# Closing RMS norm of the last token half: squares split, column sums, row broadcast and the order of the output scaling

A Trainium2 kernel in raw Bass, reviewed for correctness before it was run.

## The reference

~~~python
import math
import jax, jax.numpy as jnp
from jax import lax
import numpy as np
D_MODEL = 1024
BATCH = 1
SEQ = 1024
DEPTH = 2
GRID_W = 64
CTX_LEN = 256
N_MIXERS = 2
MIXER_MLA = 0
MIXER_CONV = 1
N_HEADS = 8
QK_NOPE = 128
QK_ROPE = 64
V_HEAD = 128
Q_LORA = 256
KV_LORA = 128
CONV_W = 3
D_FF = ((8 * D_MODEL + 3 * 256 - 1) // (3 * 256)) * 256
ROPE_THETA = 10000.0
NORM_EPS = 1e-6
Q_BLOCK = 128
ATTN_SCALE = 1.0 / math.sqrt(QK_NOPE + QK_ROPE)
N_MLA_LAYERS = (DEPTH + N_MIXERS - 1) // N_MIXERS
N_CONV_LAYERS = DEPTH // N_MIXERS
kernel_name = "hybrid_mla_shortconv_dit_block"
def rmsnorm(x, w):
    xf = x.astype(jnp.float32)
    y = xf * lax.rsqrt(jnp.mean(xf * xf, axis=-1, keepdims=True) + NORM_EPS)
    return (y * w.astype(jnp.float32)).astype(x.dtype)
def modulate(h, shift, scale):
    return h * (1 + scale) + shift
def axial_angles(n_tok):
    rows = n_tok // GRID_W
    row, col = jnp.meshgrid(jnp.arange(rows), jnp.arange(GRID_W), indexing="ij")
    row = row.reshape(-1).astype(jnp.float32)
    col = col.reshape(-1).astype(jnp.float32)
    n_freq = QK_ROPE // 4
    freqs = ROPE_THETA ** (-jnp.arange(n_freq, dtype=jnp.float32) / n_freq)
    return row[:, None] * freqs, col[:, None] * freqs
def rotate_half(x, ang):
    x1, x2 = jnp.split(x, 2, axis=-1)
    cos, sin = jnp.cos(ang), jnp.sin(ang)
    return jnp.concatenate([x1 * cos - x2 * sin, x2 * cos + x1 * sin], axis=-1)
def axial_rope(x, ang_row, ang_col):
    extra = x.ndim - 3
    shp = (ang_row.shape[0],) + (1,) * extra + (ang_row.shape[1],)
    xr, xc = jnp.split(x.astype(jnp.float32), 2, axis=-1)
    out = jnp.concatenate([rotate_half(xr, ang_row.reshape(shp)),
                           rotate_half(xc, ang_col.reshape(shp))], axis=-1)
    return out.astype(x.dtype)
def mla_qkv(h, w_dq, q_norm, w_uq, w_dkv, kv_norm, w_ukv):
    b, n, _ = h.shape
    q = (rmsnorm(h @ w_dq, q_norm) @ w_uq).reshape(b, n, N_HEADS, QK_NOPE + QK_ROPE)
    kv_a = h @ w_dkv
    kv = (rmsnorm(kv_a[..., :KV_LORA], kv_norm) @ w_ukv).reshape(b, n, N_HEADS, QK_NOPE + V_HEAD)
    return (q[..., :QK_NOPE], q[..., QK_NOPE:],
            kv[..., :QK_NOPE], kv_a[..., KV_LORA:], kv[..., QK_NOPE:])
def attend(q_nope, q_rope, k_nope, k_rope, v):
    s = (jnp.einsum("bqhd,bkhd->bhqk", q_nope, k_nope)
         + jnp.einsum("bqhr,bkr->bhqk", q_rope, k_rope))
    p = jax.nn.softmax(s.astype(jnp.float32) * ATTN_SCALE, axis=-1).astype(v.dtype)
    return jnp.einsum("bhqk,bkhd->bqhd", p, v)
def mla_mixer(h_lat, h_ctx, w_dq, q_norm, w_uq, w_dkv, kv_norm, w_ukv, w_o,
              ang_row, ang_col, with_ctx_out):
    b, n, _ = h_lat.shape
    qn_l, qr_l, kn_l, kr_l, v_l = mla_qkv(h_lat, w_dq, q_norm, w_uq, w_dkv, kv_norm, w_ukv)
    qr_l = axial_rope(qr_l, ang_row, ang_col)
    kr_l = axial_rope(kr_l, ang_row, ang_col)
    qn_c, qr_c, kn_c, kr_c, v_c = mla_qkv(h_ctx, w_dq, q_norm, w_uq, w_dkv, kv_norm, w_ukv)
    k_nope = jnp.concatenate([kn_c, kn_l], axis=1)
    k_rope = jnp.concatenate([kr_c, kr_l], axis=1)
    v = jnp.concatenate([v_c, v_l], axis=1)
    nb = n // Q_BLOCK
    def to_blocks(t):
        return jnp.moveaxis(t.reshape(b, nb, Q_BLOCK, *t.shape[2:]), 1, 0)
    o = lax.map(lambda q: attend(q[0], q[1], k_nope, k_rope, v), (to_blocks(qn_l), to_blocks(qr_l)))
    o = jnp.moveaxis(o, 0, 1).reshape(b, n, N_HEADS * V_HEAD)
    y_lat = o @ w_o
    y_ctx = None
    if with_ctx_out:
        o_c = attend(qn_c, qr_c, kn_c, kr_c, v_c)
        y_ctx = o_c.reshape(b, h_ctx.shape[1], N_HEADS * V_HEAD) @ w_o
    return y_lat, y_ctx
def short_conv(h, w_in, w_conv, w_out):
    b_g, c_g, xv = jnp.split(h @ w_in, 3, axis=-1)
    u = lax.conv_general_dilated(c_g * xv, w_conv[:, None, :], window_strides=(1,),
                                 padding=[(CONV_W // 2, CONV_W // 2)],
                                 dimension_numbers=("NWC", "WIO", "NWC"),
                                 feature_group_count=D_MODEL)
    return (b_g * u) @ w_out
def swiglu(h, w_gate, w_up, w_down):
    return (jax.nn.silu(h @ w_gate) * (h @ w_up)) @ w_down
def setup_inputs(seed: int = 0) -> dict:
    key = jax.random.key(seed)
    ks = jax.random.split(key, 24)
    f32 = jnp.float32
    def nrm(k, shape, scale):
        return jax.random.normal(k, shape, f32) * scale
    def gain(k, shape):
        return 1.0 + 0.02 * jax.random.normal(k, shape, f32)
    d = D_MODEL
    return {
        "x": nrm(ks[0], (BATCH, SEQ, d), 1.0),
        "c": nrm(ks[1], (BATCH, d), 1.0),
        "ctx": nrm(ks[2], (BATCH, CTX_LEN, d), 1.0),
        "c_ctx": nrm(ks[3], (d,), 1.0),
        "ada_w": nrm(ks[4], (DEPTH, d, 6 * d), 0.5 * d ** -0.5),
        "ada_b": nrm(ks[5], (DEPTH, 6 * d), 0.02),
        "norm_mix": gain(ks[6], (DEPTH, d)),
        "norm_ffn": gain(ks[7], (DEPTH, d)),
        "mla_w_dq": nrm(ks[8], (N_MLA_LAYERS, d, Q_LORA), d ** -0.5),
        "mla_q_norm": gain(ks[9], (N_MLA_LAYERS, Q_LORA)),
        "mla_w_uq": nrm(ks[10], (N_MLA_LAYERS, Q_LORA, N_HEADS * (QK_NOPE + QK_ROPE)), Q_LORA ** -0.5),
        "mla_w_dkv": nrm(ks[11], (N_MLA_LAYERS, d, KV_LORA + QK_ROPE), d ** -0.5),
        "mla_kv_norm": gain(ks[12], (N_MLA_LAYERS, KV_LORA)),
        "mla_w_ukv": nrm(ks[13], (N_MLA_LAYERS, KV_LORA, N_HEADS * (QK_NOPE + V_HEAD)), KV_LORA ** -0.5),
        "mla_w_o": nrm(ks[14], (N_MLA_LAYERS, N_HEADS * V_HEAD, d), (N_HEADS * V_HEAD) ** -0.5),
        "conv_w_in": nrm(ks[15], (N_CONV_LAYERS, d, 3 * d), d ** -0.5),
        "conv_w": nrm(ks[16], (N_CONV_LAYERS, CONV_W, d), CONV_W ** -0.5),
        "conv_w_out": nrm(ks[17], (N_CONV_LAYERS, d, d), d ** -0.5),
        "ffn_w_gate": nrm(ks[18], (DEPTH, d, D_FF), d ** -0.5),
        "ffn_w_up": nrm(ks[19], (DEPTH, d, D_FF), d ** -0.5),
        "ffn_w_down": nrm(ks[20], (DEPTH, D_FF, d), D_FF ** -0.5),
        "final_norm": gain(ks[21], (d,)),
    }
def reference(x, c, ctx, c_ctx, ada_w, ada_b, norm_mix, norm_ffn,
              mla_w_dq, mla_q_norm, mla_w_uq, mla_w_dkv, mla_kv_norm, mla_w_ukv, mla_w_o,
              conv_w_in, conv_w, conv_w_out, ffn_w_gate, ffn_w_up, ffn_w_down, final_norm):
    d = D_MODEL
    ang_row, ang_col = axial_angles(x.shape[1])
    silu_c = jax.nn.silu(c)
    silu_cc = jax.nn.silu(c_ctx)
    for i in range(DEPTH):
        mixer = i % N_MIXERS
        j = i // N_MIXERS
        ctx_live = any(k % N_MIXERS == MIXER_MLA for k in range(i + 1, DEPTH))
        sh1, sc1, g1, sh2, sc2, g2 = jnp.split((silu_c @ ada_w[i] + ada_b[i])[:, None, :], 6, axis=-1)
        n_ctx_mod = 6 if ctx_live else (2 if mixer == MIXER_MLA else 0)
        mc = None
        if n_ctx_mod:
            mc = jnp.split(silu_cc @ ada_w[i][:, :n_ctx_mod * d] + ada_b[i][:n_ctx_mod * d], n_ctx_mod)
        h = modulate(rmsnorm(x, norm_mix[i]), sh1, sc1)
        if mixer == MIXER_MLA:
            h_c = modulate(rmsnorm(ctx, norm_mix[i]), mc[0], mc[1])
            y, y_c = mla_mixer(h, h_c, mla_w_dq[j], mla_q_norm[j], mla_w_uq[j], mla_w_dkv[j],
                               mla_kv_norm[j], mla_w_ukv[j], mla_w_o[j], ang_row, ang_col, ctx_live)
        else:
            y = short_conv(h, conv_w_in[j], conv_w[j], conv_w_out[j])
            y_c = None
            if ctx_live:
                h_c = modulate(rmsnorm(ctx, norm_mix[i]), mc[0], mc[1])
                y_c = short_conv(h_c, conv_w_in[j], conv_w[j], conv_w_out[j])
        x = x + g1 * y
        x = x + g2 * swiglu(modulate(rmsnorm(x, norm_ffn[i]), sh2, sc2),
                            ffn_w_gate[i], ffn_w_up[i], ffn_w_down[i])
        if ctx_live:
            ctx = ctx + mc[2] * y_c
            ctx = ctx + mc[5] * swiglu(modulate(rmsnorm(ctx, norm_ffn[i]), mc[3], mc[4]),
                                       ffn_w_gate[i], ffn_w_up[i], ffn_w_down[i])
    return rmsnorm(x, final_norm)
_drawn_inputs = setup_inputs
def setup_inputs(seed=0):
    import zlib
    import numpy as np
    out = dict(_drawn_inputs(seed))
    spreads = {}
    factors = {'ctx': 6.91,
     'norm_mix': 4.946,
     'norm_ffn': 6.331,
     'mla_q_norm': 8.0,
     'mla_kv_norm': 8.0,
     'final_norm': 2.752}
    for name, (base, spread) in spreads.items():
        noise = np.random.default_rng([zlib.crc32(name.encode()), seed]).standard_normal(out[name].shape)
        drawn = base * np.exp(spread * noise) if base else spread * noise
        out[name] = __import__('jax').numpy.asarray(drawn.astype(out[name].dtype))
    for name, factor in factors.items():
        out[name] = (out[name] * factor).astype(out[name].dtype)
    return out
~~~

## The kernel before

This version passed the check below.

Parts that the change does not touch are left out, as marked.

~~~python
from collections import defaultdict
from contextlib import ExitStack
import numpy as np
import concourse.bass as bass
from concourse import mybir
F32 = mybir.dt.float32
F32R = mybir.dt.float32r
ALU = mybir.AluOpType
ACT = mybir.ActivationFunctionType
AX_X = mybir.AxisListType.X
P = 128
D = 1024
T = 1024
TC = 256
TK = T + TC
KD = D // P
HT = 512
HEADS = 8
NOPE, ROPE, VH = 128, 64, 128
QL, KVL = 256, 128
QK = QL // P
FF = 2816
FFN_BLOCKS = FF // (2 * P)
CONV_BLOCKS = D // (2 * P)
EPS = 1e-6
SCALE = float(1.0 / np.sqrt(NOPE + ROPE))
KT = TK // P
HW = 2 * P + P + 2 * P
SHIFT1, SCALE1, GATE1, SHIFT2, SCALE2, GATE2 = range(6)
N_PE_MOD = 2 * KD
N_ATT_MOD = 4 * KD
PRO_TILES = 4
W_KV, W_KR, W_Q0, W_Q1 = range(PRO_TILES)
MASK16 = [(p + 16) % 32 for p in range(32)]
COND = 32
SEL_BANK = (4, 5)
# ... lines 37 to 55 left out
RING_KINDS = ("T", "OH", "B", "W", "R", "Q")
SPLIT_KINDS = {"T", "W", "Q"}
QUERY_STAGE = (("W", 0), ("R", 0), ("R", 1), ("Q", 0), ("Q", 1))
NORM_AT = {4: 0, 8: 1, 12: 2}
MOD_AT = {5: 0, 7: 1}
MOD_LAST = {1: (2, 0), 3: (2, 1), 5: (3, 0), 7: (3, 1)}
PARTS_AT = {6: (0,), 7: (1,), 8: (2,), 9: (3,), 0: (4,), 1: (5, 6), 2: (7,), 3: (8,), 4: (9, 10), 5: (11,)}
EXP_AT = {9: 0, 2: 1, 4: 2, 6: 3}
EARLY_PARTS = 4
# ... lines 65 to 107 left out
PRE_ITEMS = [("HW", -3, 0), ("UV", -3, 0), ("W", -3, 0), ("R", -3, 0), ("Q", -3, 0)]
FIRST_ITEMS = ([item for n in range(9) for item in
# ... lines 110 to 116 left out
QUERY_B_SUM, QUERY_B_ROWS = ("S", 0, 2), ("S", 0, 4)
QUERY_B_DIAG, QUERY_B_LAST = ("M", 0, 0), ("M", 0, 1)
TOK_ORDER = (2, 0, 1)
# ... lines 120 to 123 left out
J_XA, J_CTX, J_XB, J_QA, J_KVC, J_KVA, J_KVB, J_QB, J_MIX = range(9)
# ... lines 125 to 136 left out
AFTER = [(mod_col(0, SHIFT2), 2), (mod_col(1, SHIFT1), 3), (mod_col(1, SHIFT2), 4)]
GATES = [mod_col(0, GATE1), mod_col(0, GATE2), mod_col(1, GATE1), mod_col(1, GATE2)]
A, B = 0, 1
# ... lines 140 to 143 left out
CONV_AT = PRO_TILES + 8 + 6 * FFN_BLOCKS
# ... lines 145 to 168 left out
GATE, UP = 0, 1
WINO = FFN_BLOCKS - 1
KH = KD // 2
PRODUCTS = ((GATE, "A11"), (GATE, "A12"), (UP, "A11"), (UP, "A12"), (GATE, "S2"), (GATE, "S3"), (UP, "S2"),
            (UP, "S3"), (GATE, "S1"), (UP, "S1"), (GATE, "A22"), (UP, "A22"), (GATE, "S4"), (UP, "S4"))
PRODUCTS_END = ((GATE, "A11"), (GATE, "A12"), (UP, "A11"), (UP, "A12"), (GATE, "S2"), (GATE, "S3"), (UP, "S2"),
                (UP, "S3"), (GATE, "A22"), (UP, "A22"), (GATE, "S1"), (UP, "S1"), (GATE, "S4"), (UP, "S4"))
WINO_B = {"A11": "B11", "A12": "B21", "S4": "B22", "A22": "T4", "S1": "T1", "S2": "T2", "S3": "T3"}
SUMS = ("S3", "S1", "S2", "S4")
N_PROD = len(PRODUCTS)
READS = (("C11", GATE), ("C11", UP), ("U2", GATE), ("U3", GATE), ("U2", UP), ("U3", UP), ("U5", GATE), ("C22", GATE),
         ("U5", UP), ("C22", UP), ("C21", GATE), ("C21", UP), ("C12", GATE), ("C12", UP))
READS_END = (("C11", GATE), ("C11", UP), ("U2", GATE), ("U3", GATE), ("U2", UP), ("U3", UP), ("C21", GATE),
             ("C21", UP), ("U5", GATE), ("C22", GATE), ("U5", UP), ("C22", UP), ("C12", GATE), ("C12", UP))
READ_OF = {"C11": "A12", "U2": "S2", "U3": "S3", "C22": "S1", "U5": "S1", "C21": "A22", "C12": "S4"}
LAST_READ = {"A12": "C11", "S2": "U2", "S3": "U3", "S1": "C22", "A22": "C21", "S4": "C12"}
CORNERS = ("C11", "C22", "C21", "C12")
CORNERS_END = ("C11", "C21", "C22", "C12")
CORNER_F = {"C11": 0, "C12": 0, "C21": 1, "C22": 1}
CORNER_HALF = {"C11": 0, "C12": 1, "C21": 0, "C22": 1}
# ... lines 189 to 212 left out
TILES = tile_stream()
TILE_N = {key: n for n, (key, _, _) in enumerate(TILES)}
TILE_SLOT = {key: slot for key, _, slot in TILES}
# ... lines 216 to 218 left out
PJ_CONV = PJ_F0 + 8
PJ_F1 = PJ_CONV + 12 * CONV_BLOCKS
GL_F0 = 16
GL_CONV = GL_F0 + 4 * FFN_BLOCKS
GL_F1 = GL_CONV + 4 * CONV_BLOCKS
UNITS = ((A, 0), (A, 1), (B, 0), (B, 1))
PAIR_A = [(f, k) for k in range(KD - 2) for f in range(2)] + [(f, k) for f in range(2) for k in range(KD - 2, KD)]
PAIR_B = [(0, 0), (0, 1)] + [(f, k - 2 * f) for k in range(2, KD) for f in (1, 0)] + [(1, KD - 2), (1, KD - 1)]
CONV_E = (("c", A, 0), ("x", A, 0), ("b", A, 0), ("c", A, 1), ("x", A, 1), ("b", A, 1),
          ("c", B, 0), ("x", B, 0), ("c", B, 1), ("x", B, 1), ("b", B, 0), ("b", B, 1))
E_AT = {key: n for n, key in enumerate(CONV_E)}
CS_AT = {key: n for n, key in enumerate(key for key in CONV_E if key[0] != "x")}
ZM_AT = {key: n for n, key in enumerate(key for key in CONV_E if key[0] == "x")}
N_F0_MOD = 6 * KD
ROWS_OF = {s: range(6 * s - 6, 6 * s) for s in range(1, WINO - 1)}
CONV_FIRST = (("c", 0), ("x", 0), ("b", 0), ("c", 1), ("x", 1), ("b", 1))
CONV_SLOT = {("c", 0): 0, ("x", 0): 1, ("b", 0): 6, ("c", 1): 2, ("x", 1): 3, ("b", 1): 7}
PASSES = HEADS // 2 - 1
RING_FIRST = len(ring_items(PRE_ITEMS + FIRST_ITEMS))
RING_PASS = len(ring_items([item for gb in range(4) for item in group_script(gb, False)]))
RING_LAST = len(ring_items([item for gb in range(4) for item in group_script(gb, True)]))
LAST_QUERY = RING_FIRST + PASSES * RING_PASS - 1
RING_ALL = RING_FIRST + PASSES * RING_PASS + RING_LAST + 1
PREP = {(1, 1): ("wo", 0), (1, 3): ("wo", 1), (1, 6): ("o", 0, A), (1, 8): ("o", 1, A),
        (2, 1): ("wo", 2), (2, 6): ("o", 2, A), (2, 8): ("o", 3, A),
        (2, 9): ("wo", 3), (3, 3): ("o", 0, B), (3, 4): ("o", 1, B), (3, 5): ("o", 2, B), (3, 6): ("o", 3, B)}
def build(nc, x_t, ctx_t, cc, c_row, ada_pe, ada_rows, vec, consts, rope, head_w, stream, out_t):
# ... lines 246 to 375 left out
    ps = ctx.enter_context(nc.psum_tensor("ps", [P, 8, 512], F32))
    flat = ps[:].rearrange("p b n -> p (b n)")
    def sem(name):
        return ctx.enter_context(nc.semaphore("s_" + name))
# ... lines 380 to 392 left out
    const_set, silu_done, ada_mm, mod_set, mod_p, mod_c, mod_out, mod_used, sv_set = (
        sem(n) for n in "const_set silu_done ada_mm mod_set mod_p mod_c mod_out mod_used sv_set".split())
    sqd, sqa, st_sum, st_sd, st_dg, st_bc, st_rs, n_lo = (
        sem(n) for n in "sqd sqa st_sum st_sd st_dg st_bc st_rs n_lo".split())
    t_hi, t_lo, pj, dn, xe = (sem(n) for n in ("t_hi", "t_lo", "pj", "dn", "xe"))
    kv_sq, q_sq, kr_t, kr_sh, kr_rot, kv_done, kr_done, q_done, tok_t, tok_h, tok_done = (
        sem(n) for n in "kv_sq q_sq kr_t kr_sh kr_rot kv_done kr_done q_done tok_t tok_h tok_done".split())
    hw_h, hw_l, uv_h, uv_l, rg, ra, rd, s_mm, mx, ex, ri, pv, ol_r, ol_l, q_sh, q_rot, q_ready = (
        sem(n) for n in "hw_h hw_l uv_h uv_l rg ra rd s_mm mx ex ri pv ol_r ol_l q_sh q_rot q_ready".split())
    o_h, sil, gm, cs, zm, gl, fin = (sem(n) for n in ("o_h", "sil", "gm", "cs", "zm", "gl", "fin"))
    v = sem("v")
    wait_end = sem("wait_end")
    in_q = [sem(f"in_q{n}") for n in range(4)]
    in_dn = [sem("in_dn0"), sem("in_dn1")]
    op_h, op_l, op_sum, prod = sem("op_h"), sem("op_l"), sem("op_sum"), sem("prod")
    b_sum, b_h, b_l, b_set = sem("b_sum"), sem("b_h"), sem("b_l"), sem("b_set")
    part_1, part_in, corner_act, corner_full, corner_top, dn_h, dn_l = (
        sem(n) for n in "part_1 part_in corner_act corner_full corner_top dn_h dn_l".split())
    in_cv, cv_h, cv_l = [sem(f"in_cv{n}") for n in range(6)], sem("cv_h"), sem("cv_l")
    warmed, sv_ctx, sel_set = sem("warmed"), sem("sv_ctx"), sem("sel_set")
    gp = sem("gp")
    modf_c = sem("modf_c")
    h_mul, h_top = sem("h_mul"), sem("h_top")
    sq_end, fin_a, fin_p = sem("sq_end"), sem("fin_a"), sem("fin_p")
    sq_last = [tmp[0], tmp[1], ab[0], ab[1]]
    HALF = (slice(0, HT), slice(HT, T))
    ALL = slice(None)
    def acc_of(j):
        if j == J_XB:
            return rstd[0]
        if j in (J_MIX + 2, J_MIX + 6):
            return acc_a
        return acc[1 if j in (J_CTX, J_KVC, J_KVB, J_QB) else 0] if j < J_MIX else acc[j % 2]
    def sq_of(j, n):
        return (sq_a if j in (J_MIX + 2, J_MIX + 6) else sq)[n % 2]
    def rstd_of(j):
        if j <= J_XB:
            return rx[j]
        return rstd[1 if j in (J_KVC, J_KVB, J_QB) else 0] if j < J_MIX else rstd[j % 2]
    def squares_home(j, k):
        if j == J_CTX:
            return sq4[k % 4][:, TC * (k // 4):TC * (k // 4 + 1)]
        return sq4[k % 4][:]
    SOURCES = {"a": (x0[0], x0_hi[0], x0_lo[0], HT, 0), "ctx": (ctx_sb, ctx_hi, ctx_lo, TC, KD),
               "b": (x0[1], x0_hi[1], x0_lo[1], HT, 2 * KD)}
    def k_cols(t, first, end, k):
# ... lines 439 to 443 left out
    def mm3(out, w, wi, a, ai, start, stop):
        nc.tensor.matmul(out, w[0][wi], a[0][ai], start=start, stop=False)
        nc.tensor.matmul(out, w[0][wi], a[1][ai], start=False, stop=False)
        return nc.tensor.matmul(out, w[1][wi], a[0][ai], start=False, stop=stop)
# ... lines 448 to 471 left out
    def _(sp):
        C = Counts()
# ... lines 474 to 482 left out
        def x_half_in(half):
            for n in range(2):
                ks = slice(4 * n, 4 * n + 4)
                sp.dma_start(x0[half][:, ks, :], x_view[:, ks, HALF[half]]).then_inc(in_xh[half][n], 16)
        sp.dma_start(ident[:], consts[:, 0:P]).then_inc(in_small, 16)
        sp.dma_start(cc_sb[:].rearrange("p k j -> p (k j)"), cc).then_inc(in_small, 16)
        sp.dma_start(ones[:], consts[:, P:2 * P]).then_inc(in_small, 16)
        sp.dma_start(vecs[:], vec).then_inc(in_small, 16)
        x_view = x_t.rearrange("(k p) t -> p k t", p=P)
# ... lines 492 to 615 left out
    def _(pe):
        C = Counts()
        def job_sum(j):
# ... lines 619 to 622 left out
            elif job_n(j) == D:
                C.add("sqa", KD - 1)
                pe.wait_ge(sqa, C.at("sqa"))
            elif job_n(j) == QL:
                C.add("q_sq", 2)
# ... lines 628 to 633 left out
            if j in (J_KVB, J_QB):
                pe.wait_ge(st_rs, j)
            for t in range(job_cols(j) // P):
                for n, part in enumerate(parts):
# ... lines 638 to 646 left out
        def job_bcast(j):
            pe.wait_ge(st_dg, j + 1)
            if j >= 1:
                pe.wait_ge(st_rs, j)
            for t in range(job_cols(j) // P):
                last = nc.tensor.matmul(ps[:, job_banks(j)[1], t * P:(t + 1) * P], ones[:], diag[:, t, :],
                                        start=True, stop=True)
            last.then_inc(st_bc, 1)
        def ada_rounds(group, bank):
            for part in range(2):
# ... lines 657 to 816 left out
        def value_up(par, final=False):
            bank = ring("OH")
            pe.wait_ge(ol_l, C.at("ol_l", -1) if final else C.at("ol_l"))
            mm3(ps[:, bank, :], uv[par], (ALL, ALL), (olat_hi, olat_lo), (ALL, ALL), True, True).then_inc(rg, 1)
        turned, tiles_done = {}, {}
        def item(kind, gb, k, last_pass=False):
# ... lines 823 to 846 left out
            elif kind == "B":
# ... lines 848 to 852 left out
                nc.tensor.matmul(ps[:, bank, :], ones_r[:], inv_lo[:].rearrange("p j n -> p (j n)"),
                                 start=False, stop=True).then_inc(rg, 1)
            elif kind in ("W", "R", "Q"):
                query_item(kind, k)
# ... lines 857 to 878 left out
        pe.wait_ge(kv_done, 3)
        pe.wait_ge(st_rs, J_KVB + 1)
        pe.wait_ge(ra, C.at("ra"))
        pe.wait_ge(rd, C.at("rd"))
# ... lines 883 to 1012 left out
        def wino_block(s, job_a):
# ... lines 1014 to 1042 left out
            products(s, (UP, "S1"), (GATE, "A22"), (UP, "A22"), (GATE, "S4"), (UP, "S4"))
        def ffn_wino(phase, turn, job_b, job_a):
            inner(phase, A, turn, PAIR_A, (((1, 4), job_sum, job_b), ((1, 5), job_bcast, job_b)))
            inner(phase, B, turn, PAIR_B)
            for s in range(WINO):
                wino_block(s + (0 if phase == "f0" else WINO), job_a)
        def conv(turn, job_b, job_a):
            for blk in range(CONV_BLOCKS):
                first, end = blk == 0, blk == CONV_BLOCKS - 1
                for e, (name, half, f) in enumerate(CONV_E):
# ... lines 1053 to 1062 left out
                    for k in range(KD):
# ... lines 1064 to 1068 left out
                        if first and e == 4 and k == 1:
                            job_bcast(job_b)
                    last.then_inc(pj, 1)
                    if name == "b" and half == B and f == 0:
                        tiles_ready("conv", blk, "out", 1)
                        pe.wait_ge(gl, GL_CONV + 4 * blk + 2)
                        down(D_CONV + 2 * blk, (4, 5), (g_hi, g_lo), HALF[A])
                down_late(D_CONV + 2 * blk + 1, GL_CONV + 4 * blk + 3, job_a if end else None,
                          job_a if end else None)
        for m in range(KD):
            out_part(D_OUT + 1, m)
            if m == 1:
                value_up(1, True)
        pe.wait_ge(ra, RING_ALL)
        for m in range(KD):
            out_part(D_OUT + 2, m)
        for m in range(KD):
            out_part(D_OUT + 3, m)
            if m == 2:
                job_sum(J_MIX)
            if m == 4:
                job_bcast(J_MIX)
        ffn_wino("f0", 0, J_MIX + 1, J_MIX + 2)
        conv(1, J_MIX + 3, J_MIX + 4)
        pe.wait_ge(cs, 8 * CONV_BLOCKS)
        pe.wait_ge(zm, 4 * CONV_BLOCKS)
        ffn_wino("f1", 2, J_MIX + 5, J_MIX + 6)
        C.add("sqa", KD // 2 - 1)
        pe.wait_ge(sqa, C.at("sqa"))
        pe.wait_ge(st_rs, J_MIX + 7)
        for n, src in enumerate((acc[(J_MIX + 7) % 2], *sq_last)):
            if n:
                pe.wait_ge(sq_end, n)
            for t in range(HT // P):
                last = nc.tensor.matmul(ps[:, t, 0:1], src[:, t * P:(t + 1) * P], ones[:, 0:1],
                                        start=n == 0, stop=n == len(sq_last))
        last.then_inc(st_sum, 1)
        pe.wait_ge(st_dg, J_MIX + 8)
        for bank in (4, 5):
            for t in range(HT // P):
                last = nc.tensor.matmul(ps[:, bank, t * P:(t + 1) * P], ones[:], diag[:, t, :], start=True, stop=True)
            last.then_inc(st_bc, 1)
    @block.scalar
    def _(act):
        C = Counts()
        copy = nc.scalar.copy
        def squares(j, m, src, cols):
            if m == 0:
                act.wait_ge(st_sum, j - 1)
                dst = acc_of(j)[:, 0:cols]
            else:
                if C.n["sqa"] >= 2:
                    act.wait_ge(sqa, C.at("sqa", 1))
                C.add("sqa")
                dst = sq_of(j, C.n["sqa"])[:, 0:cols]
            nc.scalar.activation(dst, src, ACT.Square).then_inc(sqd, 1)
        def job_sqrt(j):
            n = job_cols(j) // P
            act.wait_ge(st_sum, j + 1)
            if j >= 1:
                act.wait_ge(st_dg, j)
            nc.scalar.activation(sd[:, 0:n], ps[:, job_banks(j)[0], 0:n], ACT.Sqrt, bias=eps_c[:, 0:1],
                                 scale=1.0 / job_n(j)).then_inc(st_sd, 1)
        def job_out(j):
            act.wait_ge(st_bc, j + 1)
            copy(rstd_of(j)[:, 0:job_cols(j)], ps[:, job_banks(j)[1], 0:job_cols(j)]).then_inc(st_rs, 1)
        def tile_hi(dst, k, *free):
            C.add(f"in_raw{k}", 16)
            act.wait_ge(in_raw[k], C.at(f"in_raw{k}"))
            for sem_value in free:
                act.wait_ge(*sem_value)
            copy(dst, raw[k][:]).then_inc(t_hi, 1)
        def squares_tops(j, of, first=0, end=KD):
            full, hi, _, cols, _ = SOURCES[of]
            for k in range(first, end):
                n = KD * j + k
                act.wait_ge(in_ctx if of == "ctx" else in_xh["ab".index(of)][k // 4], 16)
                if k >= 4 and j != J_CTX:
                    act.wait_ge(sq_mm, n - 3)
                nc.scalar.activation(squares_home(j, k), full[:, k, :], ACT.Square).then_inc(x_sq, 1)
                copy(hi[:, k, :], full[:, k, :]).then_inc(x_top, 1)
        def square_row(j, bank):
            act.wait_ge(sq_mm, KD * (j + 1))
            copy(acc_of(j)[:, 0:job_cols(j)], ps[:, bank, 0:job_cols(j)]).then_inc(sq_row, 1)
        def scaled_tops(of, first, end):
            top, row = (sw_hi, 1) if of == "lat" else (cw_hi, 0)
# ... lines 1155 to 1160 left out
        def ada_row_out(group, bank):
            act.wait_ge(ada_mm, 2 * group + (2 if group else 1))
            copy(ada_row[:, 0:HT], ps[:, bank, :]).then_inc(ada_row_a, 1)
        def kv_squares(j, at, n, of):
            act.wait_ge(kv_t, n)
# ... lines 1166 to 1168 left out
        def q_squares(j):
            act.wait_ge(q_t, 2 if j == J_QA else 4)
            act.wait_ge(st_sum, (J_XA if j == J_QA else J_KVB) + 1)
            nc.scalar.activation(acc_of(j)[:], tmp[0][:], ACT.Square, bias=bias_of(W_Q0, 0), scale=1.0)\
                .then_inc(q_sq, 1)
            nc.scalar.activation(sq[0][:], tmp[1][:], ACT.Square, bias=bias_of(W_Q1, 0), scale=1.0).then_inc(q_sq, 1)
        entries = [0]
        def ring_out(kind, k, gb, par, group_n):
# ... lines 1177 to 1180 left out
            if kind == "W":
                copy(wa_hi[:].rearrange("p k n -> p (k n)"), ps[:, bank, 0:QK * P]).then_inc(ra, 1)
            elif kind == "Q":
                copy(qa[par][0][:, HALF[k]], ps[:, bank, :]).then_inc(ra, 1)
            elif kind == "R":
                if k == 0 and (C.i is not None or C.n["q_ready"]):
                    act.wait_ge(q_ready, C.at("q_ready"))
                if k == 0:
                    C.add("q_ready")
                copy(qsb[k][:], ps[:, bank, :]).then_inc(ra, 1)
            elif kind == "T":
                C.add("pv")
                act.wait_ge(pv, C.at("pv"))
                copy(pt_hi[:, (10 * gb + k) % 4, :], ps[:, bank, :]).then_inc(ra, 1)
            elif kind == "B":
                copy(inv_rows[:], ps[:, bank, :]).then_inc(ra, 1)
            else:
                copy(o[:, group_n, :] if isinstance(group_n, int)
# ... lines 1199 to 1202 left out
        def split_head(n, half):
            copy(o_hi[n // 4, half][:, n % 4, :], o[:, 1 + 2 * n + half, :]).then_inc(o_h, 1)
        def prepare(what, n, half=None):
            if what == "wo":
# ... lines 1207 to 1209 left out
        def head_hi():
            C.add("in_head", 16)
            act.wait_ge(in_head, C.at("in_head"))
            copy(hw_hi[:], hraw[:, 0:HW]).then_inc(hw_h, 1)
        def value_hi(par):
            copy(uv[par][0][:], hraw[:, HW:HW + P]).then_inc(uv_h, 1)
        def exp_tile(gb, j):
            C.add("mx")
# ... lines 1218 to 1237 left out
        def mods_to_place(i):
            C.add("mod_p", 8)
            act.wait_ge(mod_p, C.at("mod_p"))
            copy(cols_of(mods, i * 8 + N_PE_MOD, 8), mod_new[:]).then_inc(mod_out, 1)
            C.add("mod_out")
        act.wait_ge(in_small, 64)
# ... lines 1244 to 1260 left out
        act.wait_ge(bias_mm, 1)
        copy(bias_row[:], ps[:, 4, :]).then_inc(bias_row_set, 1)
        square_row(J_XB, 1)
        item("HW", -3, 0)
# ... lines 1265 to 1322 left out
        def silu_of(phase, blk, unit):
            act.wait_ge(pj, unit_pj(phase, blk, unit) - 1)
            if unit_n(phase, blk, unit) > 2:
                act.wait_ge(gl, (GL_F0 if phase == "f0" else GL_F1) + 4 * blk + unit - 1)
            nc.scalar.activation(ab[unit % 2][:], ps[:, 2 * (unit % 2), :], ACT.Silu).then_inc(sil, 1)
        def h_full_of(turn, k):
            shift, _ = AFTER[turn]
# ... lines 1330 to 1332 left out
            act.wait_ge(b_set, KD * (turn // 2) + k + 1)
            copy(h[0][:, k, HALF[B]], b_full[k // KH][:, k % KH, :]).then_inc(h_top, 1)
        def operand_top(s, n):
            mat, name = products_of(s)[n]
# ... lines 1337 to 1341 left out
            if at >= 4:
                act.wait_ge(prod, at - 3)
            copy(op_hi[:, at % 4, :], operand_a(s, mat, name)).then_inc(op_h, 1)
        def b_top(phase, name):
            act.wait_ge(b_sum, 4 * turn_of(phase) + operand_b_n[name])
            copy(operand_b[name][0], operand_full[name]).then_inc(b_h, 1)
        def corner_gate(s, corner):
            gate = g_full[GATE][:, CORNER_F[corner], HALF[CORNER_HALF[corner]]]
            act.wait_ge(part_in, read_n(s, corner, GATE))
            nc.scalar.activation(gate, gate, ACT.Silu).then_inc(corner_act, 1)
        def corner_split(s, corner):
            f, cols = CORNER_F[corner], HALF[CORNER_HALF[corner]]
            act.wait_ge(corner_full, corner_n(s, corner))
            copy(g_hi[:, f, cols], g_full[UP][:, f, cols]).then_inc(corner_top, 1)
        def part_copy(s, mat):
            act.wait_ge(prod, product_n(s, mat, "A11") + 1)
            if s > 0:
                act.wait_ge(part_in, read_n(s - 1, "C12", mat))
            copy(part_u[mat][:], ps[:, product_bank(s, mat, "A11"), :]).then_inc(part_1, 1)
        def down_top(s, f):
            act.wait_ge(in_dn[f], 16 * (s + 1))
            copy(w_hi[:, 4 + f, :], w_lo_f[:, 4 + f, :]).then_inc(dn_h, 1)
        def wino_block(s, jobs_a):
            phase = "f0" if s < WINO else "f1"
# ... lines 1366 to 1417 left out
        def conv_top(n):
            slot = CONV_SLOT[CONV_FIRST[n]]
            act.wait_ge(in_cv[n], 16)
            act.wait_ge(prod, product_n(WINO - 1, UP, "S2" if n < 2 else "S1") + 1)
            copy(w_hi[:, slot, :], w_lo_f[:, slot, :]).then_inc(cv_h, 1)
        def ffn_wino(phase, turn, d_before, jobs_b, jobs_a):
            s0 = 0 if phase == "f0" else WINO
            job_sqrt(jobs_b)
# ... lines 1426 to 1437 left out
            act.wait_ge(pj, unit_pj(phase, 0, 2))
            silu_of(phase, 0, 3)
            b_top(phase, "T2")
            act.wait_ge(pj, unit_pj(phase, 0, 3))
            b_top(phase, "T3")
            for s in range(s0, s0 + WINO):
                wino_block(s, jobs_a)
        def conv_start(turn, jobs_b):
            d = down_at(WINO - 1) + 3
            for k in range(KD):
                h_top_of(turn, A, k)
                if k in (2, 4, 6):
                    conv_top(1 + k // 2)
                if k >= 5:
                    squares_of(jobs_b, d, k - 5)
            squares_of(jobs_b, d, 3)
            conv_top(5)
            for m in range(4, KD):
                squares_of(jobs_b, d, m)
        def final(jobs_b):
            d = down_at(2 * WINO - 1) + 3
            for m in range(KD // 2):
                squares_of(jobs_b, d, m)
            for m in range(KD // 2, KD):
                act.wait_ge(xe, 8 * d + m + 1)
                nc.scalar.activation(sq_last[m - KD // 2][:], x[:, m, HALF[B]], ACT.Square).then_inc(sq_end, 1)
            act.wait_ge(st_sum, jobs_b + 1)
            nc.scalar.activation(sd[:], ps[:, 0:4, 0], ACT.Sqrt, bias=eps_c[:, 0:1], scale=1.0 / D)\
                .then_inc(st_sd, 1)
            for m in range(KD - 2, KD):
                nc.scalar.mul(x[:, m, HALF[B]], x[:, m, HALF[B]],
                              norm_w[:, 4 * KD + m:4 * KD + m + 1]).then_inc(fin_a, 1)
            act.wait_ge(st_bc, jobs_b + 2)
            copy(rstd[B][:], ps[:, 5, :]).then_inc(st_rs, 1)
        def gate_out(blk, name, half, f):
            act.wait_ge(pj, conv_pj(blk, name, half, f))
            if name == "c":
                if half == B:
                    act.wait_ge(zm, conv_zm(blk, A, f))
                elif blk > 0:
                    act.wait_ge(zm, conv_zm(blk - 1, B, f))
                else:
                    act.wait_ge(gl, GL_CONV)
                dst = ab[f]
            else:
                if half == B:
                    act.wait_ge(gl, GL_CONV + 4 * blk + f + 1)
                elif blk > 0:
                    act.wait_ge(gl, GL_CONV + 4 * (blk - 1) + 2 + f + 1)
                dst = bsb[f]
            copy(dst[:], ps[:, E_AT[name, half, f] % 4, :]).then_inc(cs, 1)
        def conv(turn, jobs_b, jobs_a):
            for blk in range(CONV_BLOCKS):
                first, end = blk == 0, blk == CONV_BLOCKS - 1
                d = D_CONV + 2 * blk
# ... lines 1493 to 1496 left out
                if first:
                    job_sqrt(jobs_b)
                gate_out(blk, "c", A, 1)
                if first:
# ... lines 1501 to 1570 left out
    def _(dve):
        C = Counts()
# ... lines 1573 to 1578 left out
        def job_diag(j):
# ... lines 1580 to 1582 left out
            if j >= 1:
                dve.wait_ge(st_bc, j)
            nc.vector.tensor_tensor(diag[:, 0:n, :], ident[:].unsqueeze(1).broadcast_to([P, n, P]),
                                    rr[:, 0:n].unsqueeze(2).broadcast_to([P, n, P]), ALU.mult).then_inc(st_dg, 1)
# ... lines 1587 to 1620 left out
        def by_rstd(dst, bank, x_job, n_pj):
            n = job_cols(x_job)
            dve.wait_ge(pj, n_pj)
            dve.wait_ge(st_rs, x_job + 1)
            return nc.vector.tensor_tensor(dst, ps[:, bank, 0:n], rx[x_job][:, 0:n], ALU.mult)
        def latents(j, at, of):
            part = kvf[:, at:at + job_cols(j)]
            dve.wait_ge(st_rs, j + 1)
            own(nc.vector.tensor_scalar(part, part, bias_of(W_KV, of), kvn_w, ALU.add, ALU.mult))
            own(nc.vector.tensor_tensor(part, part, rstd_of(j)[:, 0:job_cols(j)], ALU.mult))
# ... lines 1631 to 1649 left out
        def queries(j, half, parts=range(QK)):
            dve.wait_ge(st_rs, j + 1)
            for k in parts:
                own(nc.vector.tensor_scalar(tmp[k][:], tmp[k][:], bias_of(W_Q0 + k, 0), qn_w[:, k:k + 1], ALU.add,
                                            ALU.mult))
                own(nc.vector.tensor_tensor(tmp[k][:], tmp[k][:], rstd_of(j)[:], ALU.mult))
                own(nc.vector.tensor_copy(qn_hi[:, k, HALF[half]], tmp[k][:]))
                lo_part(qn_lo[:, k, HALF[half]], tmp[k][:], qn_hi[:, k, HALF[half]]).then_inc(q_done, 1)
        entries = [0]
        def ring_lo(kind, k, gb, par):
# ... lines 1660 to 1807 left out
        lows("ctx", 0, KD)
        by_rstd(tmp[0][:], 0, J_XA, 1).then_inc(q_t, 1)
        dve.wait_ge(sv_ctx, 1)
        scaled_lows("ctx", W_KV, W_Q0)
        by_rstd(tmp[1][:], 1, J_XA, 2).then_inc(q_t, 1)
        ada_row_out(1, 5)
        job_diag(J_CTX)
# ... lines 1815 to 1859 left out
        item("F", -3, 0)
        by_rstd(tmp[0][:], 3, J_XB, 9).then_inc(q_t, 1)
        by_rstd(tmp[1][:], 4, J_XB, 10).then_inc(q_t, 1)
        for at, b in enumerate(TOK_ORDER):
            n = min(4, KT - 4 * b)
# ... lines 1865 to 1885 left out
        def h_scaled(turn, half, k):
# ... lines 1887 to 1889 left out
            nc.vector.scalar_tensor_tensor(out=tmp[k % 2][:], in0=x[:, k, HALF[half]], scalar=svec[:, row, k:k + 1],
                                           in1=rstd[half][:], op0=ALU.mult, op1=ALU.mult).then_inc(h_mul, 1)
        def h_low(turn, half, k):
            shift, _ = AFTER[turn]
# ... lines 1894 to 1897 left out
        def h_chunks(turn, half, first, end):
            for k in range(first, end):
                if k == 0:
                    dve.wait_ge(st_rs, J_MIX + 2 * turn + half + 1)
                    h_scaled(turn, half, 0)
                if k + 1 < KD:
                    h_scaled(turn, half, k + 1)
                h_low(turn, half, k)
        def ffn_inner(phase, blk, unit):
# ... lines 1907 to 1913 left out
            own(nc.vector.tensor_copy(g_hi[:, f, HALF[half]], ab[unit % 2][:]))
            lo_part(g_lo[:, f, HALF[half]], ab[unit % 2][:], g_hi[:, f, HALF[half]]).then_inc(gl, 1)
        def finish(half, m):
            nc.vector.scalar_tensor_tensor(out=x[:, m, HALF[half]], in0=x[:, m, HALF[half]],
                                           scalar=norm_w[:, 4 * KD + m:4 * KD + m + 1], in1=rstd[half][:],
# ... lines 1919 to 1924 left out
        def h_full_chunks(phase, turn):
            dve.wait_ge(st_rs, J_MIX + 2 * turn + B + 1)
            h_scaled(turn, B, 0)
            for k in range(KD):
# ... lines 1929 to 1977 left out
        def part(s, what, mat):
# ... lines 1979 to 1992 left out
            else:
                dst = g_full[mat][:, f, cols]
            nc.vector.tensor_tensor(dst, src, ps[:, at, :], ALU.add).then_inc(part_in, 1)
        def corner_mult(s, corner):
            f, cols = CORNER_F[corner], HALF[CORNER_HALF[corner]]
# ... lines 1998 to 2101 left out
        def wino_end(s, gate, job_a):
# ... lines 2103 to 2135 left out
            corner_low(s, "C12")
        def ffn_wino(phase, turn, gate, job_b, job_a):
            s0 = 0 if phase == "f0" else WINO
            job_diag(job_b)
# ... lines 2140 to 2154 left out
                if s == WINO - 2:
                    dve.wait_ge(modf_c, N_F0_MOD)
                    own(nc.vector.tensor_tensor(mods[:, 48:96], mods[:, 48:96], adab[:, 48:96], ALU.add))
                    scale_vec(3, mods[:, mod_col(1, SCALE1):mod_col(1, SCALE1) + KD], 2).then_inc(sv_set, 1)
                    scale_vec(4, mods[:, mod_col(1, SCALE2):mod_col(1, SCALE2) + KD], 3).then_inc(sv_set, 1)
        def conv_start(turn, gate):
            d = down_at(WINO - 1) + 3
            dve.wait_ge(sv_set, 3)
            for k in range(KD):
                h_chunks(turn, A, k, k + 1)
                if k < 4:
                    to_x(d, k, gate)
            for n in range(2, 6):
                conv_low(n)
                to_x(d, n + 2, gate)
        def conv_low(n):
            slot = CONV_SLOT[CONV_FIRST[n]]
            dve.wait_ge(cv_h, n + 1)
            lo_part(w_lo[:, slot, :], w_lo_f[:, slot, :], w_hi[:, slot, :]).then_inc(cv_l, 1)
        def final(gate, job_b):
            d = down_at(2 * WINO - 1) + 3
            for m in range(4):
                to_x(d, m, gate)
            dve.wait_ge(st_rs, job_b)
            for m in range(4, KD):
                finish(A, m - 4)
                to_x(d, m, gate)
            for m in range(4, KD):
                finish(A, m)
            job_diag(job_b)
            dve.wait_ge(st_bc, job_b + 1)
            for m in range(KD - 2):
                nc.vector.scalar_tensor_tensor(out=x[:, m, HALF[B]], in0=x[:, m, HALF[B]],
                                               scalar=norm_w[:, 4 * KD + m:4 * KD + m + 1], in1=ps[:, 4, :],
                                               op0=ALU.mult, op1=ALU.mult).then_inc(fin, 1)
        def product(blk, half, f):
            dve.wait_ge(cs, conv_cs(blk, "c", half, f))
            dve.wait_ge(pj, conv_pj(blk, "x", half, f))
            nc.vector.tensor_tensor(zb[f][:, 1 + half * HT:1 + (half + 1) * HT], ab[f][:],
                                    ps[:, E_AT["x", half, f] % 4, :], ALU.mult).then_inc(zm, 1)
        def filtered(blk, half, f):
            u, at = tmp[f][:], half * HT
            tap = [conv_w[:, 3 * (2 * blk + f) + n:3 * (2 * blk + f) + n + 1] for n in range(3)]
            dve.wait_ge(zm, conv_zm(blk, B, f))
            if half == B:
                dve.wait_ge(gl, GL_CONV + 4 * blk + f + 1)
            elif blk > 0:
# ... lines 2202 to 2208 left out
        def gated(blk, half, f):
# ... lines 2210 to 2213 left out
            lo_part(g_lo[:, f, HALF[half]], u, g_hi[:, f, HALF[half]]).then_inc(gl, 1)
        def conv(turn, gate, job_b, job_a):
            for f in range(2):
                own(nc.vector.memset(zb[f][:], 0.0))
# ... lines 2218 to 2315 left out
    def _(pool):
        C = Counts()
        def add_squares(j, m, cols):
# ... lines 2319 to 2321 left out
            nc.gpsimd.tensor_tensor(acc_of(j)[:, 0:cols], acc_of(j)[:, 0:cols], sq_of(j, C.n["sqa"])[:, 0:cols],
                                    ALU.add).then_inc(sqa, 1)
            pool.wait_ge(sqa, C.at("sqa"))
        def rotate(a, b, half, done):
            pool.wait_ge(in_tab, 16)
# ... lines 2327 to 2339 left out
                if kind == "R":
                    rotate_queries(k)
        rotate_queries(0)
        for kind, _, k in FIRST_ITEMS:
            if kind == "R":
                rotate_queries(k)
        passes = HEADS // 2 - 1
        with pool.Fori(0, passes) as i:
            C.enter(i, {"q_sh": 4, "gp": 8})
            for gb in range(4):
                group(gb, False)
            C.leave(passes)
        for gb in range(4):
            group(gb, True)
        def squares_sum(j):
            for m in range(1, KD):
                add_squares(j, m, HT)
        squares_sum(J_MIX)
        squares_sum(J_MIX + 1)
        for j in range(J_MIX + 2, J_MIX + 7):
            squares_sum(j)
        for m in range(1, KD // 2):
            add_squares(J_MIX + 7, m, HT)
        pool.wait_ge(st_rs, J_MIX + 8)
        for m in range(KD - 2, KD):
            pool.wait_ge(fin_a, m - KD + 3)
            nc.gpsimd.tensor_tensor(x[:, m, HALF[B]], x[:, m, HALF[B]], rstd[B][:], ALU.mult).then_inc(fin_p, 1)
def kernel(x, c, ctx, c_ctx, ada_w, ada_b, norm_mix, norm_ffn, mla_w_dq, mla_q_norm, mla_w_uq, mla_w_dkv,
           mla_kv_norm, mla_w_ukv, mla_w_o, conv_w_in, conv_w, conv_w_out, ffn_w_gate, ffn_w_up, ffn_w_down,
           final_norm):
    import concourse.bacc as bacc
    from concourse.bass_utils import run_bass_kernel_spmd
    def cols(w):
        w = np.asarray(w)
        return w.reshape(KD, P, -1, P).transpose(2, 1, 0, 3).reshape(-1, P, D)
    def rows(w):
        return np.asarray(w).reshape(-1, P, D)
    def per_feature(a):
        return np.asarray(a).reshape(-1, P).T
    ada_w = np.asarray(ada_w)
    uq = np.asarray(mla_w_uq)[0].reshape(QL, HEADS, NOPE + ROPE)
    ukv = np.asarray(mla_w_ukv)[0].reshape(KVL, HEADS, NOPE + VH)
    q_rope = uq[:, :, NOPE:].reshape(QK, P, HEADS, ROPE).transpose(2, 1, 0, 3)
# ... lines 2383 to 2424 left out
    aps = [nc.dram_tensor(name, a.shape, F32, kind="ExternalInput").ap() for name, a in arrays.items()]
    out_t = nc.dram_tensor("out_t", (D, T), F32, kind="ExternalOutput").ap()
# ... lines 2427 to 2430 left out
~~~

## The change

The change shortens the kernel's tail, where the final norm of half B waits on one chain of squares, column sums, square root, diagonal and broadcast. Five of the eight square chunks now go through the Pool accumulator and three go straight to the tensor engine, which starts from a direct chunk so that the accumulator is needed one step later. Five small matmuls keep the tensor engine busy while the diagonal is made. The row is then broadcast once into bank 4 for both the vector engine and the scalar engine, and two half-A outputs are scaled before the last residual additions so that their stores start sooner.

~~~diff
--- before.py
+++ after.py
@@ -413,9 +413,9 @@
     gp = sem("gp")
     modf_c = sem("modf_c")
     h_mul, h_top = sem("h_mul"), sem("h_top")
     sq_end, fin_a, fin_p = sem("sq_end"), sem("fin_a"), sem("fin_p")
-    sq_last = [tmp[0], tmp[1], ab[0], ab[1]]
+    sq_last = [tmp[0], tmp[1], ab[0]]
     HALF = (slice(0, HT), slice(HT, T))
     ALL = slice(None)
     def acc_of(j):
         if j == J_XB:
@@ -1092,23 +1092,25 @@
         conv(1, J_MIX + 3, J_MIX + 4)
         pe.wait_ge(cs, 8 * CONV_BLOCKS)
         pe.wait_ge(zm, 4 * CONV_BLOCKS)
         ffn_wino("f1", 2, J_MIX + 5, J_MIX + 6)
-        C.add("sqa", KD // 2 - 1)
-        pe.wait_ge(sqa, C.at("sqa"))
+        C.add("sqa", KD // 2)
         pe.wait_ge(st_rs, J_MIX + 7)
-        for n, src in enumerate((acc[(J_MIX + 7) % 2], *sq_last)):
-            if n:
-                pe.wait_ge(sq_end, n)
+        for n, src in enumerate((sq_last[0], acc[(J_MIX + 7) % 2], sq_last[1], sq_last[2])):
+            if n == 1:
+                pe.wait_ge(sqa, C.at("sqa"))
+            else:
+                pe.wait_ge(sq_end, max(n, 1))
             for t in range(HT // P):
                 last = nc.tensor.matmul(ps[:, t, 0:1], src[:, t * P:(t + 1) * P], ones[:, 0:1],
                                         start=n == 0, stop=n == len(sq_last))
         last.then_inc(st_sum, 1)
+        for n in range(5):
+            nc.tensor.matmul(ps[:, 6, 0:P], ones[:], ident[:], start=True, stop=True)
         pe.wait_ge(st_dg, J_MIX + 8)
-        for bank in (4, 5):
-            for t in range(HT // P):
-                last = nc.tensor.matmul(ps[:, bank, t * P:(t + 1) * P], ones[:], diag[:, t, :], start=True, stop=True)
-            last.then_inc(st_bc, 1)
+        for t in range(HT // P):
+            last = nc.tensor.matmul(ps[:, 4, t * P:(t + 1) * P], ones[:], diag[:, t, :], start=True, stop=True)
+        last.then_inc(st_bc, 1)
     @block.scalar
     def _(act):
         C = Counts()
         copy = nc.scalar.copy
@@ -1455,21 +1457,21 @@
             for m in range(4, KD):
                 squares_of(jobs_b, d, m)
         def final(jobs_b):
             d = down_at(2 * WINO - 1) + 3
-            for m in range(KD // 2):
+            for m in range(KD - 3):
                 squares_of(jobs_b, d, m)
-            for m in range(KD // 2, KD):
+            for m in range(KD - 3, KD):
                 act.wait_ge(xe, 8 * d + m + 1)
-                nc.scalar.activation(sq_last[m - KD // 2][:], x[:, m, HALF[B]], ACT.Square).then_inc(sq_end, 1)
+                nc.scalar.activation(sq_last[m - KD + 3][:], x[:, m, HALF[B]], ACT.Square).then_inc(sq_end, 1)
             act.wait_ge(st_sum, jobs_b + 1)
             nc.scalar.activation(sd[:], ps[:, 0:4, 0], ACT.Sqrt, bias=eps_c[:, 0:1], scale=1.0 / D)\
                 .then_inc(st_sd, 1)
             for m in range(KD - 2, KD):
                 nc.scalar.mul(x[:, m, HALF[B]], x[:, m, HALF[B]],
                               norm_w[:, 4 * KD + m:4 * KD + m + 1]).then_inc(fin_a, 1)
-            act.wait_ge(st_bc, jobs_b + 2)
-            copy(rstd[B][:], ps[:, 5, :]).then_inc(st_rs, 1)
+            act.wait_ge(st_bc, jobs_b + 1)
+            copy(rstd[B][:], ps[:, 4, :]).then_inc(st_rs, 1)
         def gate_out(blk, name, half, f):
             act.wait_ge(pj, conv_pj(blk, name, half, f))
             if name == "c":
                 if half == B:
@@ -2172,13 +2174,16 @@
             dve.wait_ge(cv_h, n + 1)
             lo_part(w_lo[:, slot, :], w_lo_f[:, slot, :], w_hi[:, slot, :]).then_inc(cv_l, 1)
         def final(gate, job_b):
             d = down_at(2 * WINO - 1) + 3
+            dve.wait_ge(st_rs, job_b)
+            for m in range(2):
+                finish(A, m)
             for m in range(4):
                 to_x(d, m, gate)
-            dve.wait_ge(st_rs, job_b)
             for m in range(4, KD):
-                finish(A, m - 4)
+                if m < 6:
+                    finish(A, m - 2)
                 to_x(d, m, gate)
             for m in range(4, KD):
                 finish(A, m)
             job_diag(job_b)
@@ -2357,9 +2362,9 @@
         squares_sum(J_MIX)
         squares_sum(J_MIX + 1)
         for j in range(J_MIX + 2, J_MIX + 7):
             squares_sum(j)
-        for m in range(1, KD // 2):
+        for m in range(1, KD - 3):
             add_squares(J_MIX + 7, m, HT)
         pool.wait_ge(st_rs, J_MIX + 8)
         for m in range(KD - 2, KD):
             pool.wait_ge(fin_a, m - KD + 3)
~~~

## The check

The check is the build for the chip, then a run in the instruction-level simulator with its race detector on. The run must end, and the outputs must be finite and agree with the reference within bounds. The ways it can end:

A. it passes
B. a data race: two accesses to the same memory (SBUF, PSUM or DRAM) that nothing orders, a PSUM bank conflict among them
C. a semaphore race: a wait that different increments can meet, or an increment or clear that is not ordered with a wait and can change what the wait sees
D. deadlock or hang: instructions wait on each other for ever, whether the build finds the cycle, the simulator stops, or the run times out
E. NaN or inf turns up in an output or on the way
F. wrong values: finite, but they differ from the reference by more than the check allows
G. a read of memory that was never written or still holds another tile's data, or an access out of bounds
H. the build refuses the kernel: no space, an operand or instruction that the hardware rules do not allow, or a check of the builder such as low-precision accumulation
I. the chip stops the program with an error

## The review, before the run

**Bank 4 after the broadcast (least trusted).** The old code broadcast twice, into banks 4 and 5, with one `st_bc` increment each. The vector engine waited for `job_b + 1` and read `ps[:, 4, :]`. The scalar engine waited for `jobs_b + 2` and copied `ps[:, 5, :]`.

Now one group of four matmuls fills bank 4 and increments `st_bc` once, to J_MIX+8. Two engines wake on that same value:
- Scalar: `act.wait_ge(st_bc, jobs_b + 1)`, then `copy(rstd[B][:], ps[:, 4, :])`.
- Vector: `dve.wait_ge(st_bc, job_b + 1)`, then six `scalar_tensor_tensor` instructions with `in1=ps[:, 4, :]`.

Nothing orders the copy against those six reads. The copy increments `st_rs`, which only Pool awaits afterwards. The vector side increments `fin`, which the scalar engine does not await here. Both cover 512 columns on all 128 partitions.

By the vector engine's cycle table, one vector pass costs about (120+512)/0.96 ≈ 660 ns, so six take about 4 µs. The scalar copy costs about (172+512)/1.2 ≈ 570 ns. The scalar engine has only two multiplications between its square root and this wait, so overlap is almost certain.

The bytes stored in bank 4 are safe, since both accesses only read. The bank is not: the Trainium skill's page "PSUM — Partial Sum Buffer" counts a ScalarE read against a VectorE read of the same bank and quadrant as a collision. The second bank in the old version kept these readers apart. The doubt is whether the detector reports read against read.

**Column sums, banks 0 to 3.** The first source is now `sq_last[0]`, after `sq_end` ≥ 1. That follows `xe` ≥ 8d+6, so additions 0 to 5 are done. The old start, on `sqa`, guaranteed only additions 0 to 3. The new order is stronger. `start` is at n=0 and `stop` at n=3=`len(sq_last)`, with one group per bank.

**Counts.**
- `sqa`: Pool's `range(1, KD - 3)` gives 4 increments, and PE adds `KD // 2` = 4. The scalar engine's m=0..4 supplies the seed and four squares.
- `sq_end`: three increments. PE waits for 1, 2 and 3 at n=0, 2 and 3. All eight chunks enter once.
- `st_rs`: one final increment to J_MIX+8, which matches Pool.
- `st_bc`: the removed J_MIX+9 has no waiter left in the code shown.

**Dummy matmuls in bank 6.** They follow `sq_end` ≥ 3, hence `xe` ≥ 8d+8, so every residual addition has finished with its bank. Nothing reads the result. `ident` and `ones` are loaded fp32 constants; `job_diag` also only reads `ident`.

**Square buffers.** `tmp[0]`, `tmp[1]` and `ab[0]` are written one chunk later than before, at m=5, 6 and 7, so earlier users are at least as well ordered. `acc[1]` matches `acc_of(J_MIX+7)`.

**Vector order and deadlock.** `dve.wait_ge(st_rs, job_b)` now precedes `to_x(d, 0, gate)`. If PE needed those additions to reach the half-A broadcast, this would hang. `conv_start` already has this shape after the first FFN: `h_chunks(turn, A, 0, 1)` waits for the half-A `st_rs` before its first `to_x`, with the same PE routine `wino_block`. The hidden part of that routine leaves a small risk.

**Half-A output.** Finishes still run 0 to 7, so cumulative `fin` waits keep their meaning. The `st_rs` wait follows the half-A squares, so overwriting `x` is safe. Half B's `x` is overwritten only after all sums have completed.

**Numerics and dtypes.** Only the order of an fp32 sum changes. The broadcast value is unchanged, and no new narrow PSUM write appears.

Chances: A 36%, B 54%, C 2%, D 4%, E 1%, F 1%, G 1%, H 1%, I 0%.

Forecast: B.

## The result

The version failed with a data race.

~~~text
PsumBankConflict: PSUM bank conflict (core 0): Activation READ(ps) and the earlier DVE READ(ps) both use PSUM bank 4, partitions 0-31, and nothing orders them: the earlier instruction is DVE instruction #2454 and engine Activation is only synchronized with DVE instructions through #2448. Two engines may not access one 2048-byte PSUM bank within the same 32-partition quadrant at the same time, reads included and whether or not their bytes overlap (here partitions 0-127 on DVE and 0-127 on Activation): the bank is one single-ported RAM per partition and the hardware does not arbitrate. On trn2 the NEFF runs to completion and NRT reports TRAINIUM_NC_ERROR_TYPE_PSUM_COLLISION (NRT_EXEC_COMPLETED_WITH_ERR, code 1004), a colliding read can return corrupted data and a colliding Activation or DVE write is mostly dropped; measured for every pairing of a PE write, an Activation read or write and a DVE read or write in one block, clean across quadrants and across banks. Order the two with a semaphore wait, or put them on different banks. (neuron-cc's scheduler fences such pairs, in a pass concourse does not run; Tile serializes the accesses to each PSUM bank.)
Prior Instruction I-20808 : DVE TensorScalarPtr out=[dt.float32@x_149_set+5632:[[8192, 128], [1, 512]]] in=[dt.float32@x_149_set+5632:[[8192, 128], [1, 512]], dt.float32@vecs_52_set+133:[[163, 128], [1, 1]], dt.float32@ps_set+2048:[[4096, 128], [1, 512]]] op0=AluOpType.mult reverse0=False op1=AluOpType.mult reverse1=False apply_transpose=False is_tensor_scalar_addr=False is_scalar_tensor_tensor=True is_tensor_tensor_scan=False negate_second_output=False  update:S[s_fin]++1
Current Instruction I-15670 : ACT TensorCopy wait:S[s_st_bc]>=16 out=[dt.float32@rstd1_106_set:[[512, 128], [1, 512]]] in=[dt.float32@ps_set+2048:[[4096, 128], [1, 512]]]  update:S[s_st_rs]++1
~~~

## The repair

A later version passed the same check. Against the failing version:

~~~diff
--- before.py
+++ after.py
@@ -1101,21 +1101,22 @@
             else:
                 pe.wait_ge(sq_end, max(n, 1))
             for t in range(HT // P):
                 last = nc.tensor.matmul(ps[:, t, 0:1], src[:, t * P:(t + 1) * P], ones[:, 0:1],
                                         start=n == 0, stop=n == len(sq_last))
         last.then_inc(st_sum, 1)
         for n in range(5):
             nc.tensor.matmul(ps[:, 6, 0:P], ones[:], ident[:], start=True, stop=True)
         pe.wait_ge(st_dg, J_MIX + 8)
-        for t in range(HT // P):
-            last = nc.tensor.matmul(ps[:, 4, t * P:(t + 1) * P], ones[:], diag[:, t, :], start=True, stop=True)
-        last.then_inc(st_bc, 1)
+        for bank in (4, 5):
+            for t in range(HT // P):
+                last = nc.tensor.matmul(ps[:, bank, t * P:(t + 1) * P], ones[:], diag[:, t, :], start=True, stop=True)
+            last.then_inc(st_bc, 1)
     @block.scalar
     def _(act):
         C = Counts()
         copy = nc.scalar.copy
         def squares(j, m, src, cols):
             if m == 0:
                 act.wait_ge(st_sum, j - 1)
                 dst = acc_of(j)[:, 0:cols]
             else:
@@ -1463,20 +1464,20 @@
             for m in range(KD - 3, KD):
                 act.wait_ge(xe, 8 * d + m + 1)
                 nc.scalar.activation(sq_last[m - KD + 3][:], x[:, m, HALF[B]], ACT.Square).then_inc(sq_end, 1)
             act.wait_ge(st_sum, jobs_b + 1)
             nc.scalar.activation(sd[:], ps[:, 0:4, 0], ACT.Sqrt, bias=eps_c[:, 0:1], scale=1.0 / D)\
                 .then_inc(st_sd, 1)
             for m in range(KD - 2, KD):
                 nc.scalar.mul(x[:, m, HALF[B]], x[:, m, HALF[B]],
                               norm_w[:, 4 * KD + m:4 * KD + m + 1]).then_inc(fin_a, 1)
-            act.wait_ge(st_bc, jobs_b + 1)
-            copy(rstd[B][:], ps[:, 4, :]).then_inc(st_rs, 1)
+            act.wait_ge(st_bc, jobs_b + 2)
+            copy(rstd[B][:], ps[:, 5, :]).then_inc(st_rs, 1)
         def gate_out(blk, name, half, f):
             act.wait_ge(pj, conv_pj(blk, name, half, f))
             if name == "c":
                 if half == B:
                     act.wait_ge(zm, conv_zm(blk, A, f))
                 elif blk > 0:
                     act.wait_ge(zm, conv_zm(blk - 1, B, f))
                 else:
                     act.wait_ge(gl, GL_CONV)
~~~

## Which parts matter

Each of these was run through the same check:

- only the part of the repair at lines 1110 to 1112 (from `for t in range(HT // P):`) of the failing version: failed with a data race, as before
- only the part of the repair at lines 1472 to 1473 (from `act.wait_ge(st_bc, jobs_b + 1)`) of the failing version: deadlocked ("DeadlockException: Deadlock detected! / simulate(): machine quiescent with 3 timeline(s) still parked — deadlock: /   core 0 I-15670: parked on SemWait { wait: SyncWait { sync_type: semaphore, id: 166, ant_name: Some("s_st_bc"), wait_mode: sem_ge_imm, wait_value: Some(17), wait_reg: None }, receive_overhead_ns: 8 }")

## Why

**The fault.** The change folds two row broadcasts into one. Before it, the tensor engine looped `for bank in (4, 5):` and incremented `st_bc` after each bank. The vector engine waited for `job_b + 1` and read `ps[:, 4, :]`. The scalar engine waited for `jobs_b + 2` and copied `ps[:, 5, :]`.

After the change only `ps[:, 4, t * P:(t + 1) * P]` is written, with one increment. Both readers now wait for the same value and use the same bank:
- scalar: `act.wait_ge(st_bc, jobs_b + 1)`, then `copy(rstd[B][:], ps[:, 4, :])`;
- vector: `dve.wait_ge(st_bc, job_b + 1)`, then six `scalar_tensor_tensor` with `in1=ps[:, 4, :]`.

**The message in numbers.** `J_MIX` is 8 and the last job is `J_MIX + 7` = 15, so `jobs_b + 1` is 16. That is the `S[s_st_bc]>=16` on the scalar copy. The PSUM offset 2048 in both operands is 4 × 512 fp32 elements, the start of bank 4.

The vector instruction's output starts at `x`+5632 = 5 × 1024 + 512. That is chunk m = 5 of half B, the sixth and last trip of `for m in range(KD - 2)`. It is instruction #2454. If the six are numbered consecutively, they are #2449 to #2454.

The scalar engine is known to be behind the vector engine only through #2448. That fits the diagonal multiply in `job_diag`: its `st_dg` increment releases the tensor engine, whose `st_bc` increment releases the copy. Nothing ties the copy to any of the six reads. The vector side increments `fin`, which `final` on the scalar engine never awaits. The copy increments `st_rs`, which the vector engine does not await after that point in `final`.

Neither party writes to bank 4, so this is not a data hazard on its bytes. It is two engines on one single-ported bank with no order between them.

**The repair.** It restores both halves of the old arrangement. The tensor engine fills banks 4 and 5 again, with an increment after each. The scalar engine again waits for `jobs_b + 2` = 17 and copies bank 5. The vector reads stay on bank 4, so the two readers no longer share a bank. That cures the conflict and does not merely hide it.

Each half alone fails, as the part runs show:
- With only the tensor engine's part, bank 5 is filled but the scalar engine still copies bank 4 on value 16. The same race is reported.
- With only the scalar engine's part, the single remaining increment ends `st_bc` at 16. The tensor engine has issued its last `st_bc` increment, which is its last instruction shown. The scalar engine's later wait for 17 has no increment left to meet it. The message shows it parked there. Three timelines are parked in all, and the other two are not printed.

**What has nothing to do with it.** The split of squares into five and three, the reordered column sums, the five matmuls into bank 6 and the earlier half-A finishes are untouched by the repair, and the repaired version passed.

**What is not settled.** One broadcast could be kept if the scalar copy and the six vector reads were ordered by a semaphore. That would serialise them on bank 4 (not run). No run shows what the second broadcast costs in time.

## On a chip

It would probably do harm on a chip: both readers wake on the same semaphore value, and if their reads of bank 4 overlap, the run ends with status 1004 and the colliding reads can return wrong data, which would reach half B's output. This rests on the Trainium skill's page "PSUM — Partial Sum Buffer", which reports a ScalarE read against a VectorE read in one bank and quadrant raising the error on every measured execute; that this kernel's reads overlap in time was not run on a chip.

## The review in hindsight

The review named the fault and chose the right letter. The deciding step was to list every reader of bank 4 after the broadcast, with the value that wakes it, and then to look for an edge between them: "Nothing orders the copy against those six reads." It closed the two candidates, `st_rs` and `fin`, by noting that only Pool awaits the first afterwards and that the scalar engine does not await the second. It also read the old second bank correctly, as the thing that "kept these readers apart".

One flaw is the weight left on A. The review gave 36% and named one doubt about this fault: "The doubt is whether the detector reports read against read." The skill page it cited already lists read against read as a collision, and the statement of the check counts a PSUM bank conflict as a data race. Together these left less room for doubt than that figure.

The places it found sound (the `sqa` and `sq_end` counts, the bank 6 matmuls) and the one it left with a small risk (the earlier `st_rs` wait) all remain in the version that passed.

## What to carry to other kernels

When a change merges two PSUM copies of the same value into one, list the engines that read it: two engines reading one bank in the same quadrant need a semaphore between them or separate banks, even if neither writes. A duplicate that looks redundant may be what keeps two readers apart. If such a duplicate is restored, the producer's second write and the consumer's own bank, with a wait that covers that write, must come back together: here one half alone still raced and the other deadlocked.
